# Two-layer transformer with gated-linear, latent and differential attention and an MLP

A Trainium2 kernel in Tile, and a series of changes to it. Each change is traced through the code, then its result is given.

The kernel runs two layers over 640 tokens; each layer computes three attention branches (gated linear, latent and differential), merges them and applies an MLP. `load_w` brings a weight in by DMA into a "raw" tile, ScalarE copies it to a high part and VectorE or GpSimd forms the low part, and TensorE multiplies with both parts into PSUM. Tiles come from pools with a fixed slot count per tag in `TAGS` and `PSB`; a PSUM name that the open pool does not list falls back to the tag "g". Generators such as `mla_keys` and the entries of `fillq` are advanced a few steps at a time between the attention steps of `mla_attend`, so that projections overlap with attention. Tile orders the engines from the reads and writes of each tile, while the code order fixes in which order the tiles of a tag get their slots.

## The inputs

The reference program's inputs, by name, type and shape:

~~~text
x_prompt: float32 [1, 128, 1024]
x_sample: float32 [1, 512, 1024]
state_gla: float32 [1, 2, 2, 4, 64, 128]
cache_mla_ckv: float32 [1, 2, 128, 256]
cache_mla_krope: float32 [1, 2, 128, 32]
cache_diff_k: float32 [1, 2, 128, 4, 2, 64]
cache_diff_v: float32 [1, 2, 128, 4, 128]
c: float32 [1, 1024]
c_ctx: float32 [1024]
w_mod: float32 [2, 1024, 6144]
b_mod: float32 [2, 6144]
g_norm1: float32 [2, 1024]
g_norm2: float32 [2, 1024]
w_in: float32 [2, 1024, 6848]
w_gla_a2: float32 [2, 2, 16, 256]
b_gla_a: float32 [2, 2, 256]
g_gla_out: float32 [2, 128]
g_mla_qa: float32 [2, 384]
g_mla_kva: float32 [2, 256]
w_mla_uq: float32 [2, 384, 768]
w_mla_uk: float32 [2, 256, 512]
w_mla_uv: float32 [2, 256, 512]
g_mla_q: float32 [2, 96]
g_mla_k: float32 [2, 96]
g_diff_q: float32 [2, 64]
g_diff_k: float32 [2, 64]
lam_qk: float32 [2, 4, 64]
g_diff_sub: float32 [2, 128]
w_o_gla: float32 [2, 512, 1024]
w_o_mla: float32 [2, 512, 1024]
w_o_diff: float32 [2, 512, 1024]
w_out: float32 [2, 1024, 1024]
w_mlp1: float32 [2, 1024, 4096]
w_mlp2: float32 [2, 4096, 1024]
~~~

## The kernel

This version passes the check below. Parts that the changes do not touch are left out, as marked.

~~~python
import math
from contextlib import ExitStack, contextmanager
import numpy as np
import concourse.bacc as bacc
import concourse.bass as bass
import concourse.tile as tile
from concourse import mybir
from concourse.bass_utils import run_bass_kernel_spmd
F32 = mybir.dt.float32
F32R = mybir.dt.float32r
I32 = mybir.dt.int32
U8 = mybir.dt.uint8
AF = mybir.ActivationFunctionType
ALU = mybir.AluOpType
AX = mybir.AxisListType
PSUM = bass.MemoryType.PSUM
DRAM = bass.MemoryType.DRAM
D = 1024
DEPTH = 2
NL = 512
NP = 128
T = NL + NP
EPS = 1e-6
GRID_W = 64
HALVES = ((0, 256), (256, 640))
PARTS = (((0, 256, 0),), ((256, 512, 0), (512, 640, 1)))
LEVELS = (64, 32, 16, 8, 4, 2)
VEC = 32
MB = (2, 4)
KN = 9
TAGS = {
    "wraw": ("w", 2), "whi": ("w", 3), "wlo": ("w", 3), "xraw": ("w2", 1), "xhi": ("w2", 3), "xlo": ("w2", 3), "hh": ("h", 8), "hl": ("h", 8),
    "sm_m": ("small", 4), "sm_b": ("small", 4), "sm_s0": ("small", 4), "sm_s1": ("small", 4), "sm_r": ("small", 4),
    "rowb": ("tab", 1), "tabmq": ("tab", 1), "tabmk": ("tab", 1), "lampr": ("tab", 1),
    "krn": ("tab", 1), "aan": ("tab", 1), "krg": ("tab", 1), "krc": ("tab", 1), "sskr": ("tab", 1),
    "nlam": ("tab", 1), "ghalf": ("tab", 1), "gsub": ("tab", 1), "gqk": ("tab", 1),
    "x": ("x", 8), "sqacc": ("nrm", 1), "sqt": ("nrm", 2), "nt": ("nrm", 3),
    "ya": ("gla", 2), "yb": ("yb", 2), "yc": ("dif", 4), "pd0": ("dif", 4), "pd1": ("dif", 2), "gth": ("gth", 3),
    "qdn": ("lat", 5), "kvn": ("lat", 5), "junk": ("lat", 1), "ckvc": ("lat", 1), "latp": ("lat", 2),
    "latq": ("latT", 6), "latk": ("latT", 4),
    "gla_q": ("gla", 1), "gla_k": ("gla", 1), "gla_es": ("gla", 1), "gla_p": ("gla", 10), "gla_v": ("gla", 5),
    "wa2": ("gla", 1), "aT": ("gla", 2), "gla_t0": ("gla", 2), "gla_t1": ("gla", 2),
    "gla_t2": ("gla", 2), "gla_A": ("gla", 2), "gla_o": ("gla", 2),
    **{f"gla_z{h}": ("gla", 1) for h in LEVELS},
    "mla_sq": ("mla", 1), "mla_v": ("mla", 6), "mla_kn": ("mla", KN), "mla_qn": ("mla", 5),
    "mla_pp": ("mla", 2), "mla_qh": ("mla", 2), "mla_ql": ("mla", 2), "mla_kh": ("mla", 2), "mla_kl": ("mla", 2),
    "pt": ("att", 4), "mla_th": ("mla", 2), "mla_tl": ("mla", 2), "mla_tmp": ("mla", 1), "mla_tmp2": ("mla", 1),
    "rt1_32": ("tab", 1), "rt2_32": ("tab", 1), "rt1_64": ("dif", 1), "rt2_64": ("dif", 1),
    "tabdq": ("dif", 1), "tabdk": ("dif", 1), "df_q": ("dif", 5), "df_k": ("dfr", 5), "df_v": ("dif", 10),
    "df_sq": ("dif", 1), "df_q0": ("dif", 2), "df_q1": ("dif", 2), "df_k0": ("dif", 2), "df_k1": ("dif", 2), "df_kl": ("dif", 2),
    "df_kc": ("dif", 2), "df_vc": ("dif", 2), "df_at": ("dif", 3), "df_pp0": ("dif", 1), "df_pp1": ("dif", 1),
    "df_atp": ("dif", 2), "df_ysq": ("dif", 1), "df_yn": ("dif", 2),
    "yin": ("mrg", 2), "yh": ("mrg", 4), "oyh": ("mrb", 4), "oyl": ("mrb", 4), "yl": ("mrg", 4), "th": ("mrg", 2), "mh": ("mo", 8), "ml": ("mo", 8),
    "xin": ("xin", 3), "mjunk": ("mj", 1), "condb": ("mj", 1), "modw": ("mj", 1), "mraw": ("st", MB[0]), "sraw": ("st", MB[1]), "maskf": ("st", 2), "mrow": ("st", 2), "uh": ("mlp", 8), "ul": ("mlp", 8), "relu": ("mlp", 3),
}
PSB = {"pn": {"g": 6, "n": 2}, "pgla": {"g": 2, "go": 4, "gt": 2}, "patt": {"g": 2, "f": 1, "sc": 2, "y": 1}}
ROW = 448
class Net:
    def __init__(self, nc, tc, a):
        self.nc, self.tc, self.a = nc, tc, a
    def S(self, shape, dt, name):
        pool, bufs = TAGS[name] if name in TAGS else ("small", 2)
        return self.pools[pool].tile(list(shape), dt, name=name, tag=name, bufs=bufs)
    def P(self, shape, name):
        if name not in PSB[self.psn]:
            name = "g"
        return self.ps.tile(list(shape), F32, name=name, tag=name, bufs=PSB[self.psn][name])
    def load_w(self, src, shape):
        nc = self.nc
        c = "wx"[self.turn % 2] if "w2" in self.open else "w"
        self.turn += 1
        raw = self.S(shape, F32, c + "raw")
        nc.sync.dma_start(raw, src)
        hi = self.S(shape, F32R, c + "hi")
        lo = self.S(shape, F32R, c + "lo")
        nc.scalar.copy(hi, raw)
        eng = nc.gpsimd if WP[self.phase][self.turn % 2] else nc.vector
        eng.tensor_tensor(lo, raw, hi.bitcast(F32), op=ALU.subtract)
        return hi, lo
# ... lines 80 to 89 left out
    def gemm_nat(self, out, ws, hs, t0):
        n = len(hs)
        for k in range(n):
            (wh, wl), (xh, xl) = ws[k], hs[k]
            self.mm3(out, xh[:, t0:t0 + 128], xl[:, t0:t0 + 128], wh, wl, k == 0, k == n - 1)
# ... lines 95 to 105 left out
    def split(self, src, n_free, hi, lo):
        nc = self.nc
        nc.scalar.copy(hi, src)
        nc.vector.tensor_tensor(lo, src, hi.bitcast(F32), op=ALU.subtract)
    def fill(self, n):
        while n > 0 and self.fillq:
            if next(self.fillq[0], self) is self:
                self.fillq.pop(0)
            else:
                n -= 1
    @staticmethod
    def drain(g):
        for _ in g:
            pass
    def consts(self):
        nc, a = self.nc, self.a
        C = lambda shape, name, dt=F32: self.cst.tile(list(shape), dt, name=name)
# ... lines 123 to 132 left out
    def consts2(self):
        nc, a = self.nc, self.a
        C = lambda shape, name, dt=F32: self.cst.tile(list(shape), dt, name=name)
# ... lines 136 to 144 left out
    def cond(self):
        nc = self.nc
        self.csil = self.cst.tile([128, 16], F32, name="csil")
# ... lines 148 to 204 left out
    def mod_some(self, n):
        for _ in range(n):
            if self.pending:
                self.mod_tile(*self.pending.pop(0))
    def stat_begin(self):
        self.sq = self.S([128, T], F32, "sqacc")
        self.sq_first = {0: True, 1: True}
# ... lines 212 to 221 left out
    def norm_begin(self):
        self.bc = {}
        self.h = [(self.S([128, T], F32R, "hh"), self.S([128, T], F32R, "hl")) for k in range(8)]
    def norm(self, l, which, xs, half):
        self.norm_scale(half)
        self.norm_apply(l, which, xs, half, range(8))
# ... lines 228 to 272 left out
    def rope_tables(self, which):
        nc = self.nc
        for nm, g0, n, o in which:
            cs = self.S([128, 4, 2, n], F32, f"tab{nm}")
            g = self.row[:, g0:g0 + n]
            nc.gpsimd.tensor_tensor(
                cs[:, :, 0], self.rope[:, :, o:o + n], g.unsqueeze(1).to_broadcast([128, 4, n]), op=ALU.mult)
            q = n // 4
            gs = g.rearrange("p (a b c) -> p a b c", a=2, b=2)
            for tt in range(4):
                sv = self.rope[:, tt, o + n:o + 2 * n].rearrange("p (a b c) -> p a b c", a=2, b=2)
                dv = cs[:, tt, 1].rearrange("p (a b c) -> p a b c", a=2, b=2)
                for b in range(2):
                    nc.gpsimd.tensor_tensor(dv[:, :, b], sv[:, :, b], gs[:, :, 1 - b], op=ALU.mult)
            self.tab[nm] = cs
    def rotate(self, out, x, tab, tt, grp, n, eng):
        cs = self.tab[tab]
        q = n // 4
        t1 = self.S([128, grp, n], F32, f"rt1_{n}")
        t2 = self.S([128, grp, n], F32, f"rt2_{n}")
        eng.tensor_tensor(t1, x, cs[:, tt, 0].unsqueeze(1).to_broadcast([128, grp, n]), op=ALU.mult)
        for b in range(2):
            for hf in range(2):
                i0 = hf * 2 * q + (1 - b) * q
                o0 = hf * 2 * q + b * q
                eng.tensor_tensor(
                    t2[:, :, o0:o0 + q], x[:, :, i0:i0 + q],
                    cs[:, tt, 1, o0:o0 + q].unsqueeze(1).to_broadcast([128, grp, q]), op=ALU.mult)
        eng.tensor_tensor(out, t1, t2, op=ALU.add)
    def proj_tail(self, l, h):
        nc = self.nc
        w = [self.load_w(self.a["wn2"][l, j], [128, 4, 192]) for j in range(2)]
        ws = [(w[k // 4][0][:, k % 4], w[k // 4][1][:, k % 4]) for k in range(8)]
        self.krn = self.S([128, 5, 32], F32, "krn")
# ... lines 307 to 315 left out
        nc.sync.dma_start(self.a["o_kr"][l], self.krn[:, 4])
    def proj_nat(self, l, idx, h, outs, tag=("g", "f")):
        nc = self.nc
        w = [self.load_w(self.a["wn"][l, idx, j], [128, 4, 256]) for j in range(2)]
        ws = [(w[k // 4][0][:, k % 4], w[k // 4][1][:, k % 4]) for k in range(8)]
        for tt in range(5):
            p = self.P([128, 512], tag[tt % len(tag)])
            self.gemm_nat(p[:, :256], ws, h, tt * 128)
            nc.scalar.copy(outs[tt], p[:, :256])
            yield
# ... lines 326 to 345 left out
    def gla_qk(self, l, h):
        nc = self.nc
        self.qd = self.S([128, 4, T], F32, "gla_q")
        self.kd = self.S([128, 4, T], F32, "gla_k")
        for hd in range(4):
            w = self.load_w(self.a["wfm"][l, hd], [128, 8, 128])
            ws = [(w[0][:, k], w[1][:, k]) for k in range(8)]
            for c0, c1 in HALVES:
                p = self.P([128, 512], QT[hd % 2])
                n = c1 - c0
                self.gemm(p[:, :n], ws, h, c0, c1)
                for r in (0, 64):
                    nc.scalar.mul(self.qd[r:r + 64, hd, c0:c1], p[0:64, :n], 0.125)
                    nc.vector.tensor_copy(self.kd[r:r + 64, hd, c0:c1], p[64:128, :n])
    def gla_r(self, l, h, js):
        nc = self.nc
        for j in js:
            w = self.load_w(self.a["wfm"][l, 4 + j], [128, 8, 128])
            ws = [(w[0][:, k], w[1][:, k]) for k in range(8)]
            for c0, c1 in HALVES:
# ... lines 366 to 373 left out
    def gla_prefix(self, l):
        nc = self.nc
        self.PI, self.PF = [], []
        for c in range(5):
            p = self.P([128, 4, 128], "gt")
            for hd in range(4):
                nc.tensor.matmul(p[:, hd], self.g[c][:, hd * 128:hd * 128 + 128], self.tri)
            pi = self.S([128, 4, 128], F32, "gla_p")
            pf = self.S([128, 4, 128], F32, "gla_p")
            nc.scalar.copy(pi, p)
            nc.gpsimd.memset(pf[64:128, :, 0:1], 0.0)
            nc.vector.tensor_copy(pf[0:64], p[0:64])
            nc.scalar.copy(pf[64:128, :, 1:128], p[64:128, :, 0:127])
            self.PI.append(pi)
            self.PF.append(pf)
    def gla_state(self, l):
        nc = self.nc
        st = self.S([128, 4, 4, 128], F32, "gla_es")
        st = [st[:, c] for c in range(4)]
        nc.sync.dma_start(st[0][0:64], self.a["state"][l, 0:64])
        nc.sync.dma_start(st[3][64:128], self.a["state"][l, 64:128])
        ds, et = {}, self.S([128, 5, 4], F32, "gla_et")
        for c in (4, 0, 3, 1, 2):
            pi, pf = self.PI[c], self.PF[c]
            tot = pi[:, :, 127:128]
            nc.scalar.activation(et[:, c], tot.rearrange("p a b -> p (a b)"), AF.Exp)
            ek = self.S([128, 4, 128], F32, "gla_t0")
            nc.gpsimd.tensor_tensor(ek[0:64], tot[0:64].to_broadcast([64, 4, 128]), pf[0:64], op=ALU.subtract)
            nc.scalar.activation(ek[0:64], ek[0:64], AF.Exp)
            nc.scalar.activation(ek[64:128], pf[64:128], AF.Exp)
            nc.vector.tensor_tensor(ek, ek, self.kd[:, :, c * 128:c * 128 + 128], op=ALU.mult)
            p = self.P([128, 4, 128], "gt")
            for hd in range(4):
                nc.tensor.transpose(p[:, hd], ek[:, hd], self.ident)
            kn = self.S([128, 4, 128], F32, "gla_t1")
            nc.scalar.copy(kn, p)
            p = self.P([128, 4, 128], "go")
            for hd in range(4):
                nc.tensor.matmul(p[:, hd], kn[:, hd], self.v[c][:, hd * 128:hd * 128 + 128])
            ds[c] = p
            if c == 4:
                d = self.S([128, 4, 128], F32, "gla_t2")
                nc.scalar.copy(d, p)
                nc.sync.dma_start(self.a["o_st"][l], d)
        for i in range(3):
            for r, c, n in ((0, i, i + 1), (64, 3 - i, 2 - i)):
                for hd in range(4):
                    nc.vector.scalar_tensor_tensor(
                        st[n][r:r + 64, hd], st[c][r:r + 64, hd], et[r:r + 64, c, hd:hd + 1],
                        ds[c][r:r + 64, hd], op0=ALU.mult, op1=ALU.add)
        self.st = st
    def gla_chunk(self, l, c):
# ... lines 426 to 429 left out
        A = self.S([128, 4, 128], F32, "gla_A")
        def lv(ap, h):
            return ap.rearrange("p a (n u h) -> p a n u h", u=2, h=h)
        for li, h in enumerate(LEVELS + (1,)):
# ... lines 434 to 452 left out
            if h > 1:
                nc.vector.tensor_tensor(kt, k, dt, op=ALU.mult)
            p = self.P([128, 4, 128], "go")
            for hd in range(4):
                nc.tensor.matmul(p[:, hd], kt[:, hd], qt[:, hd])
# ... lines 458 to 461 left out
        if c < 4:
# ... lines 463 to 467 left out
            nc.vector.tensor_tensor(ei, ei, q, op=ALU.mult)
        o = self.P([128, 4, 128], "go")
        for hd in range(4):
            nc.tensor.matmul(o[:, hd], A[:, hd], self.v[c][:, hd * 128:hd * 128 + 128], start=True, stop=(c == 4))
# ... lines 472 to 488 left out
    def gla_chunks(self, l):
        self.qz = {}
        for h in LEVELS:
            z = self.S([128, 4, 128], F32, f"gla_z{h}")
            zv = z.rearrange("p a (n u h) -> p a n u h", u=2, h=h)
            nc = self.nc
            nc.gpsimd.memset(zv[0:64, :, :, 0], 0.0)
            nc.gpsimd.memset(zv[64:128, :, :, 1], 0.0)
            self.qz[h] = z
        for c in range(5):
            self.gla_chunk(l, c)
            self.fill(FG)
    def mla_down(self, l, h):
        self.qdn = [self.S([128, 384], F32, "qdn") for t in range(5)]
        self.kvn = [self.S([128, 256], F32, "kvn") for t in range(5)]
        gens = [self.proj_tail(l, h), self.proj_nat(l, 2, h, self.kvn),
                self.proj_nat(l, 3, h, [q[:, 0:256] for q in self.qdn])]
        for g in gens:
            for _ in range(2):
                next(g)
        for g in gens:
            self.drain(g)
    def mla_latent(self, l):
        nc = self.nc
# ... lines 513 to 529 left out
        for i in range(5):
# ... lines 531 to 540 left out
            nc.scalar.mul(hi[:, 0:512], pv, g)
            nc.vector.scalar_tensor_tensor(
                lo[:, 0:512], pv, g, hi[:, 0:512].bitcast(F32), op0=ALU.mult, op1=ALU.subtract)
            p = self.P([128, 4, 128], "t")
            nc.tensor.transpose(p[:, 0], src[4][:, f * 128:f * 128 + 128], self.ident)
            o0 = 512
            if not isq:
                self.split(cc[:, f], 128, hi[:, 512:640], lo[:, 512:640])
                o0 = 640
            f32 = self.S([128, 128], F32, "latp")
            nc.scalar.mul(f32, p[:, 0], g)
            self.split(f32, 128, hi[:, o0:o0 + 128], lo[:, o0:o0 + 128])
            if isq:
                self.qdT.append((hi, lo))
            else:
                self.ckvT.append((hi, lo))
                nc.sync.dma_start(self.a["o_ckv"][l, :, f], f32)
        self.krg = self.S([128, 6, 32], F32, "krg")
        krc = self.S([128, 32], F32, "krc")
        nc.sync.dma_start(krc, self.a["krc"][l])
        j = self.S([128, 384], F32, "junk")
        nc.scalar.activation(j[:, :32], krc, AF.Square, accum_out=self.sskr[:, 4:5])
        gk = self.row[:, 160:192]
        for tt in range(4):
            self.rotate(self.krg[:, tt:tt + 1], self.krn[:, tt:tt + 1], "mk", tt, 1, 32, nc.gpsimd)
        nc.gpsimd.tensor_tensor(self.krg[:, 4], krc, gk, op=ALU.mult)
        nc.gpsimd.tensor_tensor(self.krg[:, 5], self.krn[:, 4], gk, op=ALU.mult)
    def mla_keys(self, l, grp):
        nc = self.nc
        wk = self.load_w(self.a["wuk"][l, grp], [128, 2, 256])
        wks = [(wk[0][:, k], wk[1][:, k]) for k in range(2)]
        qn, kn = [], []
        ssq = self.S([128, 5, 4], F32, "mla_ssq")
        ssk = self.S([128, 6, 4], F32, "mla_ssk")
        rk = self.S([128, 6, 4], F32, "mla_rk")
        rq = self.S([128, 5, 4], F32, "mla_rq")
        self.up[grp] = (qn, kn, rq)
        for kt in range(6):
            p = self.P([128, 512], "g")
            self.gemm_nat(p[:, 0:256], wks, self.ckvT, kt * 128)
            k = self.S([128, 4, 96], F32, "mla_kn")
            nc.scalar.copy(k[:, :, 0:64], p[:, 0:256].rearrange("p (a b) -> p a b", a=4))
            sq = self.S([128, 4, 96], F32, "mla_sq")
            if OA:
                nc.scalar.activation(sq[:, :, 0:64], p[:, 0:256].rearrange("p (a b) -> p a b", a=4), AF.Square)
            else:
                nc.gpsimd.tensor_tensor(sq[:, :, 0:64], k[:, :, 0:64], k[:, :, 0:64], op=ALU.mult)
            nc.vector.tensor_reduce(out=ssk[:, kt], in_=sq[:, :, 0:64], axis=AX.X, op=ALU.add)
            nc.vector.tensor_scalar(ssk[:, kt], ssk[:, kt], self.sskr[:, kt:kt + 1], None, op0=ALU.add)
            kn.append(k)
            yield
        self.rsqrt(rk.rearrange("p a b -> p (a b)"), ssk.rearrange("p a b -> p (a b)"), 1.0 / 96, 24)
        for kt in range(6):
            k = kn[kt]
            nc.vector.tensor_tensor(
                k[:, :, 0:64], k[:, :, 0:64],
                rk[:, kt].unsqueeze(2).to_broadcast([128, 4, 64]), op=ALU.mult)
            nc.gpsimd.tensor_tensor(
                k[:, :, 64:96], self.krg[:, kt:kt + 1].to_broadcast([128, 4, 32]),
                rk[:, kt].unsqueeze(2).to_broadcast([128, 4, 32]), op=ALU.mult)
        wq = [self.load_w(self.a["wuq"][l, grp, :, a:b], [128, b - a, 384]) for a, b in ((0, 2), (2, 3))]
        wqs = [(wq[k // 2][0][:, k % 2], wq[k // 2][1][:, k % 2]) for k in range(3)]
        for tt in range(5):
            p = self.P([128, 512], "g")
            self.gemm_nat(p[:, :384], wqs, self.qdT, tt * 128)
            q = self.S([128, 4, 96], F32, "mla_qn")
            nc.scalar.copy(q.rearrange("p a b -> p (a b)"), p[:, :384])
            sq = self.S([128, 4, 96], F32, "mla_sq")
            if OA:
                nc.scalar.activation(sq.rearrange("p a b -> p (a b)"), p[:, :384], AF.Square)
            else:
                nc.gpsimd.tensor_tensor(sq, q, q, op=ALU.mult)
            nc.vector.tensor_reduce(out=ssq[:, tt], in_=sq, axis=AX.X, op=ALU.add)
            if tt < 4:
                self.rotate(q[:, :, 64:96], q[:, :, 64:96], "mq", tt, 4, 32, nc.gpsimd if OR else nc.vector)
            else:
                nc.vector.tensor_tensor(
                    q[:, :, 64:96], q[:, :, 64:96],
                    self.row[:, 128:160].unsqueeze(1).to_broadcast([128, 4, 32]), op=ALU.mult)
            qn.append(q)
            yield
        self.rsqrt(rq.rearrange("p a b -> p (a b)"), ssq.rearrange("p a b -> p (a b)"), 1.0 / 96, 20)
        nc.vector.tensor_scalar(rq, rq, 96.0 ** -0.5, None, op0=ALU.mult)
    def mla_values(self, l, grp):
        nc = self.nc
        w = self.load_w(self.a["wuv"][l, grp], [128, 2, 256])
        ws = [(w[0][:, k], w[1][:, k]) for k in range(2)]
        self.vv = []
        for kt in range(6):
            p = self.P([128, 512], "g")
            self.gemm_nat(p[:, 0:256], ws, self.ckvT, kt * 128)
            v = self.S([128, 2, 4, 64], F32R, "mla_v")
            vi = p[:, 0:256].rearrange("p (a b c) -> p a b c", a=2, b=2)
            nc.scalar.copy(v[:, :, 0::3], vi)
            nc.vector.tensor_tensor(v[:, :, 1], vi[:, :, 0], v[:, :, 0].bitcast(F32), op=ALU.subtract)
            nc.vector.tensor_tensor(v[:, :, 2], vi[:, :, 1], v[:, :, 3].bitcast(F32), op=ALU.subtract)
            self.vv.append(v)
    def softmax(self, sc, rq, out, tag):
# ... lines 639 to 646 left out
        return s
    def mla_stack(self, grp, hd):
        nc, gqk = self.nc, self.gqk
        qn, kn, rq = self.up[grp]
        p = self.P([128, 512], "t")
        for tt in range(4):
# ... lines 653 to 673 left out
        return qh, ql, kh, kl
    def mla_scores(self, grp, hd, qp, stk):
        nc = self.nc
        qh, ql, kh, kl = stk
        rq = self.up[grp][2]
        pts = []
        for qt in (2 * qp, 2 * qp + 1):
# ... lines 681 to 701 left out
    def mla_values_dot(self, hd, qp, pts, pv):
# ... lines 703 to 705 left out
        for k0 in (0, 2, 4):
# ... lines 707 to 718 left out
            for i in range(nk):
# ... lines 720 to 722 left out
                nc.tensor.matmul(o, vw, tl[:, i * 256:i * 256 + 256], start=False, stop=(kt == 4))
    def mla_prompt(self, grp, hd, stk, pp):
        nc = self.nc
        qh, ql, kh, kl = stk
        sc = self.P([128, 512], "t")
        self.mm3(sc[:, 0:PW], qh[:, 512:640], ql[:, 512:640], kh[:, 768 - PW:768], kl[:, 768 - PW:768], True, True)
        s = self.softmax(sc[:, PW - 128:PW], self.up[grp][2][:, 4, hd:hd + 1], pp, 0)
        rs = self.S([128, 1], F32, "sm_r")
        nc.vector.reciprocal(rs, s)
        nc.vector.tensor_scalar(pp, pp, rs, None, op0=ALU.mult)
    def mla_prompt_dot(self, pr, pp, yb, o):
        nc = self.nc
        p = self.P([128, 512], "t")
        for e in range(2):
            nc.tensor.transpose(p[:, e * 128:e * 128 + 128], pp[:, e], self.ident)
        th = self.S([128, 512], F32R, "mla_th")
        tl = self.S([128, 512], F32R, "mla_tl")
        nc.scalar.copy(th[:, 0:256], p[:, 0:256])
        nc.vector.tensor_tensor(tl[:, 0:256], p[:, 0:256], th[:, 0:256].bitcast(F32), op=ALU.subtract)
        pv = self.P([128, 512], "t")
        for e in range(2):
            vw = self.vv[5][:, pr, 2 * e:2 * e + 2].rearrange("p a b -> p (a b)")
            ps = slice(e * 256, e * 256 + PV)
            nc.tensor.matmul(pv[:, ps], vw, th[:, e * (256 - PV):e * (256 - PV) + PV], start=True, stop=False)
            nc.tensor.matmul(pv[:, ps], vw, tl[:, e * (256 - PV):e * (256 - PV) + PV], start=False, stop=True)
        for e in range(2):
            main, oth = (0, 64) if e == 0 else (64, 0)
            cs = slice(e * (128 + PV), e * (128 + PV) + 128)
            tmp = self.S([128, 128], F32, "mla_tmp2")
            nc.scalar.copy(tmp[main:main + 64], pv[oth:oth + 64, cs])
            nc.vector.tensor_tensor(
                yb[main:main + 64, 512:640], pv[main:main + 64, cs], tmp[main:main + 64], op=ALU.add)
        nc.sync.dma_start(self.yd[1][:, o], yb)
    def mla_attend(self, l):
        nc = self.nc
        steps = [(g, hd, qp) for g in range(2) for hd in range(4) for qp in range(2)]
        stk = {(0, 0): self.mla_stack(0, 0)}
        pts = {0: self.mla_scores(0, 0, 0, stk[0, 0])}
        ups, later = self.mla_keys(l, 1), None
        for i, (g, hd, qp) in enumerate(steps):
            if qp == 0 and i + 2 < len(steps):
                n = steps[i + 2][:2]
                if n == (1, 0):
                    self.drain(ups)
                stk[n] = self.mla_stack(*n)
            if i + 1 < len(steps):
                n = steps[i + 1]
                pts[i + 1] = self.mla_scores(*n, stk[n[:2]])
            if hd % 2 == 0 and qp == 0:
                yb = self.S([128, T], F32, "yb")
                pp = self.S([128, 2, 128], F32, "mla_pp")
            if qp == 0:
                pv = self.P([128, 512], "y")
                self.mla_prompt(g, hd, stk[g, hd], pp[:, hd % 2])
            self.mla_values_dot(hd, qp, pts.pop(i), pv)
            if later:
                self.mla_prompt_dot(*later)
                later = None
            for _ in range(UR[i] if i < 8 else 0):
                next(ups, None)
            self.fill(UF[i] if i < 8 else FM[i % 2])
            if qp == 1:
                main, oth = (0, 64) if hd % 2 == 0 else (64, 0)
                tmp = self.S([128, 512], F32, "mla_tmp")
                nc.scalar.copy(tmp[main:main + 64], pv[oth:oth + 64])
                nc.vector.tensor_tensor(
                    yb[main:main + 64, 0:512], pv[main:main + 64], tmp[main:main + 64], op=ALU.add)
                if hd % 2:
                    later = (hd // 2, pp, yb, g * 2 + hd // 2)
                if hd % 2 and ((g, hd) == (0, 3) or i + 1 == len(steps)):
                    self.mla_prompt_dot(*later)
                    later = None
                if (g, hd) == (0, 3):
                    self.mla_values(l, 1)
    def diff_proj(self, l, ch, i, h):
        r = [self.S([128, 256], F32, f"df_{'qkv'[i]}") for t in range(5)]
        self.raw[ch, i] = r
        return self.proj_nat(l, 4 + ch * 3 + i, h, r, ("f",) if ch else ("g", "f"))
    def diff_prep(self, l, ch, i):
        nc = self.nc
        x = self.raw[ch, i]
        tab, g0 = (("dq", 0), ("dk", 64))[i]
        ss = self.S([128, 5, 4], F32, "df_ss")
        for tt in range(5):
            sq = self.S([128, 4, 64], F32, "df_sq")
            x4 = x[tt].rearrange("p (a b) -> p a b", a=4)
            if OD:
                nc.scalar.activation(sq, x4, AF.Square)
            else:
                nc.gpsimd.tensor_tensor(sq, x4, x4, op=ALU.mult)
            nc.vector.tensor_reduce(out=ss[:, tt], in_=sq, axis=AX.X, op=ALU.add)
        r = self.S([128, 5, 4], F32, "df_r")
# ... lines 815 to 921 left out
    def diff_attend(self, l, h):
# ... lines 923 to 930 left out
        def head(ch, hd):
            stk[ch, hd] = self.diff_heads(self.raw[ch, 0], self.raw[ch, 1], hd, kcs[ch])
            s0[ch, hd] = self.S([128, 4], F32, "df_s0")
        def scores(ch, hd, qp):
            return self.diff_scores(hd, qp, stk[ch, hd], self.rqd[ch], s0[ch, hd])
# ... lines 936 to 940 left out
        def store(ch, yc):
            for e in range(2):
                nc.sync.dma_start(self.yd[2][:, ch * 2 + e], yc[e])
        for i, (ch, hd, qp) in enumerate(steps):
# ... lines 945 to 961 left out
            if ch == 0:
                for _ in range(5):
                    next(nxt, None)
            self.fill(FD[ch])
            for f in later:
                f()
# ... lines 968 to 976 left out
        self.ftag = FT
        self.fill(FE)
        for f in later:
            f()
# ... lines 981 to 1013 left out
    def gates(self, l, b, m, h):
        w = self.load_w(self.a["wfm"][l, 8 + b * 8 + m], [128, 8, 128])
        ws = [(w[0][:, k], w[1][:, k]) for k in range(8)]
        res = []
# ... lines 1018 to 1022 left out
    def gates_early(self, l, b, h, ms):
        nc = self.nc
        for m in ms:
            self.early.add((b, m))
            w = self.load_w(self.a["wfm"][l, 8 + b * 8 + m], [128, 8, 128])
            ws = [(w[0][:, k], w[1][:, k]) for k in range(8)]
            for c0, c1 in HALVES:
# ... lines 1030 to 1048 left out
    def merge(self, l, b, h):
        nc = self.nc
        if b == 0:
            self.ys = {}
            self.drain(self.merge_in(0))
        ys = self.ys[b]
        nxt = self.merge_in(b + 1) if b < 2 else iter(())
# ... lines 1056 to 1059 left out
        for m in range(8):
# ... lines 1061 to 1063 left out
            else:
                for p, (c0, c1) in zip(self.gates(l, b, m, h), HALVES):
                    nc.scalar.activation(t[:, c0:c1], p[:, :c1 - c0], AF.Tanh, scale=0.5)
            wo = self.load_w(self.a["wo"][l, b, m], [128, 4, 128])
            ws = [(wo[0][:, k], wo[1][:, k]) for k in range(4)]
            if b == 2:
# ... lines 1070 to 1083 left out
            self.mod_some(int(ML[b][m]))
        self.drain(nxt)
        return outs
    def add_res(self, l, kind, m, half, p, src, dst, o=0):
# ... lines 1088 to 1092 left out
    def order(self, head, tail):
        out = [(m, i) for i in range(2) for m in range(head)]
        out += [(m, i) for m in range(head, 8 - tail) for i in range(2)]
        return out + [(m, i) for i in range(2) for m in range(8 - tail, 8)]
    def out_proj(self, l, ms, xsrc):
# ... lines 1098 to 1101 left out
        for m, i in self.order(0, SK[0]):
            if (m, i) == (8 - SK[0], 1):
                self.norm(l, 1, xs, 0)
            if m not in wts:
                w = self.load_w(self.a["wout"][l, m], [128, 8, 128])
                wts[m] = [(w[0][:, k], w[1][:, k]) for k in range(8)]
            c0, c1 = HALVES[i]
# ... lines 1109 to 1118 left out
    def mlp(self, l, xs, h, last):
        nc = self.nc
        for j in range(4):
            hid, wts = [None] * 8, {}
            for i, half in self.order(SK[1] if j == 0 else 0, 0):
                if i not in wts:
                    w = self.load_w(self.a["w1"][l, j * 8 + i], [128, 8, 128])
                    wts[i] = [(w[0][:, k], w[1][:, k]) for k in range(8)]
                    hid[i] = (self.S([128, T], F32R, "uh"), self.S([128, T], F32R, "ul"))
# ... lines 1128 to 1139 left out
            wts = {}
            if j == 3 and not last:
                self.stat_begin()
                self.norm_begin()
            for m, i in self.order(0, SK[2] if j == 3 and not last else 0):
                if j == 3 and not last and (m, i) == (8 - SK[2], 1):
                    self.norm(l + 1, 0, xs, 0)
                if m not in wts:
                    w = self.load_w(self.a["w2"][l, j, m], [128, 8, 128])
                    wts[m] = [(w[0][:, k], w[1][:, k]) for k in range(8)]
                c0, c1 = HALVES[i]
# ... lines 1151 to 1153 left out
                if i and j < 3:
                    self.mod_some(1)
                if j == 3 and not last:
                    self.stat_add(xs[m], i)
                if j == 3:
                    dst = self.a["o_x"][:, m] if last else self.xs_dram[:, m]
                    nc.sync.dma_start(dst[:, c0:c1], xs[m][:, c0:c1])
        if not last:
            self.norm(l + 1, 0, xs, 1)
    @contextmanager
    def pool(self, *names, side=None, space=None):
        with ExitStack() as st:
            kw = {} if space is None else {"space": space}
            for n in names:
                p = st.enter_context(self.tc.tile_pool(name=n, bufs=1, side=side, reuse_waits="tile", **kw))
                self.pools[n] = p
                self.open.add(n)
                st.callback(self.open.discard, n)
            yield p
    def psum(self, name):
        st = ExitStack()
        self.ps = st.enter_context(self.pool(name, space=PSUM))
        self.psn = name
        return st
    def run(self):
        nc, tc, a = self.nc, self.tc, self.a
        self.pools, self.open, self.turn, self.phase = {}, set(), 0, 0
        with ExitStack() as top:
            op = top.enter_context
            self.cst = op(tc.tile_pool(name="cst", bufs=1))
            dr = op(tc.tile_pool(name="dr", bufs=1, space=DRAM))
            op(self.pool("small", "tab", "w", "h"))
            self.xs_dram = dr.tile([128, 8, T], F32, name="xs_dram")
            self.gd = [dr.tile([128, 8, T], F32, name=f"gd{b}") for b in range(3)]
            self.yr = dr.tile([128, 4, T], F32, name="yr")
            self.yd = [dr.tile([128, 4, T], F32, name=f"yd{b}") for b in range(3)]
# ... lines 1190 to 1224 left out
    def layer(self, l, h, w2, ps):
        nc, tc, a = self.nc, self.tc, self.a
        self.tables(l)
        self.ghalf = self.S([128, 1], F32, "ghalf")
        nc.vector.tensor_scalar(self.ghalf, self.vec[:, l, 16:17], 0.5, None, op0=ALU.mult)
        self.gsub = self.S([128, 1], F32, "gsub")
        nc.vector.tensor_scalar(self.gsub, self.vec[:, l, 24:25], 1.0 - self.lam_init, None, op0=ALU.mult)
        self.gqk = self.S([96, 1], F32, "gqk")
        nc.vector.tensor_tensor(self.gqk, self.vec[0:96, l, 22:23], self.vec[0:96, l, 23:24], op=ALU.mult)
        self.ftag = "ff"
        self.mid, self.fillq, self.early, self.up, self.raw, self.rqd = False, [], set(), {}, {}, {}
        fl, lat, latT, mla = ExitStack(), ExitStack(), ExitStack(), ExitStack()
        fl.enter_context(self.pool("gth"))
        latT.enter_context(self.pool("latT"))
        lat.enter_context(self.pool("lat"))
        self.fillq.append(self.gla_r(l, h, range(4)))
        self.fillq.append(self.gates_early(l, 0, h, range(8)))
        self.fillq.append(self.gates_early(l, 1, h, range(8)))
        self.fillq.append(self.gates_early(l, 2, h, range(8)))
        self.phase = 0
        self.mla_down(l, h)
        self.phase = 1
        self.fill(4)
        self.mla_latent(l)
        lat.close()
        w2.close()
        mla.enter_context(self.pool("yb", "att", "mla"))
        self.fill(1)
        self.drain(self.mla_keys(l, 0))
        self.fill(1)
        self.mla_values(l, 0)
        self.fill(2)
        ps.close()
        ps = self.psum("patt")
        self.mla_attend(l)
        for st in (mla, latT, ps):
            st.close()
        self.phase = 2
        dfr, gla, dif = ExitStack(), ExitStack(), ExitStack()
        dfr.enter_context(self.pool("dfr", side="right"))
        gla.enter_context(self.pool("gla"))
        ps = self.psum("pgla")
        self.gla_gates(l)
        self.gla_qk(l, h)
        self.v = [self.S([128, 512], F32, "gla_v") for t in range(5)]
        for i in range(2):
            self.drain(self.proj_nat(l, i, h, [v[:, i * 256:i * 256 + 256] for v in self.v], VT))
        self.gla_prefix(l)
        self.gla_state(l)
        self.fill(2)
        self.gla_chunks(l)
        self.drain(self.diff_proj(l, 0, 1, h))
        for st in (gla, ps):
            st.close()
        self.phase = 3
        dif.enter_context(self.pool("dif"))
        ps = self.psum("patt")
        self.rope_tables((("dq", 0, 64, 0), ("dk", 64, 64, 0)))
        self.drain(self.diff_proj(l, 0, 0, h))
        self.diff_prep(l, 0, 1)
        self.diff_prep(l, 0, 0)
        self.drain(self.diff_proj(l, 0, 2, h))
        nc.sync.dma_start(self.a["o_dv"][l, :, 0:256], self.raw[0, 2][4])
        self.fill(2)
        self.diff_attend(l, h)
        while self.mid:
            self.fill(1)
        for g in self.fillq:
            g.close()
        for st in (dif, ps, dfr):
            st.close()
        fl.close()
        pm = self.psum("pn")
        self.phase = 4
        w2 = ExitStack()
        xp, mo, nrm, xin, mrg, mrb = (ExitStack() for _ in range(6))
        self.pending = [(l, i) for i in range(16, 48)] if l == 0 else []
        if l + 1 < DEPTH:
            self.pending += [(l + 1, i) for i in range(48)]
        if self.pending:
            w2.enter_context(self.pool("mj", side="right"))
        xp.enter_context(self.pool("x"))
        nrm.enter_context(self.pool("nrm"))
        mrg.enter_context(self.pool("mrg", side="right"))
        mrb.enter_context(self.pool("mrb"))
        if self.pending:
# ... lines 1311 to 1316 left out
        mrg.close()
        self.phase = 5
        w2.enter_context(self.pool("w2", side="right"))
        xin.enter_context(self.pool("xin"))
        xs = self.out_proj(l, ms, (lambda m: a["x"][:, m]) if l == 0 else (lambda m: self.xs_dram[:, m]))
        xin.close()
        mo.close()
        self.phase = 6
        with self.pool("mlp"):
            self.mlp(l, xs, self.h, l + 1 == DEPTH)
# ... lines 1327 to 1351 left out
def _ktile(w, n):
    *b, k, m = w.shape
    return np.moveaxis(w.reshape(*b, k // 128, 128, m), -3, -2)
# ... lines 1355 to 1359 left out
def _layout(i):
# ... lines 1361 to 1388 left out
    uq = g["w_mla_uq"].reshape(DEPTH, 3, 128, 2, 384)
    d["wuq"] = np.ascontiguousarray(uq.transpose(0, 3, 2, 1, 4))
    uk = g["w_mla_uk"].reshape(DEPTH, 2, 128, 2, 256)
    uv = g["w_mla_uv"].reshape(DEPTH, 2, 128, 2, 256)
# ... lines 1393 to 1400 left out
    vec = np.zeros((128, DEPTH, VEC), f)
    vec[:, :, 0:8] = g["g_norm1"].reshape(DEPTH, 8, 128).transpose(2, 0, 1)
    vec[:, :, 8:16] = g["g_norm2"].reshape(DEPTH, 8, 128).transpose(2, 0, 1)
    vec[:, :, 16] = g["g_gla_out"].T
    vec[:, :, 17:20] = g["g_mla_qa"].reshape(DEPTH, 3, 128).transpose(2, 0, 1)
    vec[:, :, 20:22] = g["g_mla_kva"].reshape(DEPTH, 2, 128).transpose(2, 0, 1)
    vec[:, :, 22:24] = 1.0
    vec[0:64, :, 22] = g["g_mla_q"][:, 0:64].T
    vec[0:64, :, 23] = g["g_mla_k"][:, 0:64].T
    vec[:, :, 24] = g["g_diff_sub"].T
    d["vec"] = vec
    d["row"] = np.ascontiguousarray(np.concatenate(
        [g["g_diff_q"], g["g_diff_k"], g["g_mla_q"][:, 64:], g["g_mla_k"][:, 64:],
         g["lam_qk"].reshape(DEPTH, 256)], 1))
    st = g["state_gla"][0]
    d["state"] = np.ascontiguousarray(st.transpose(0, 1, 3, 2, 4).reshape(DEPTH, 128, 4, 128))
    d["ckvc"] = np.ascontiguousarray(g["cache_mla_ckv"][0].transpose(0, 2, 1).reshape(DEPTH, 2, 128, 128).transpose(0, 2, 1, 3))
    d["krc"] = np.ascontiguousarray(g["cache_mla_krope"][0])
    kd = g["cache_diff_k"][0].reshape(DEPTH, 128, 4, 128)
    d["kdc"] = np.ascontiguousarray(kd.transpose(0, 3, 2, 1))
    d["vdc"] = np.ascontiguousarray(g["cache_diff_v"][0].reshape(DEPTH, 128, 512))
    d["ident"] = np.eye(128, dtype=f)
    d["tri"] = np.triu(np.full((128, 128), 1.0 / 16.0, f))
    d["mask"] = _level_masks()
    d["rope"] = _rope_tables()
    return d
OA, OB, PW, PV = 1, 1, 256, 256
MI, MJ = 0, 1
MG = 4
SO = (((0, 1),), (0,), ((1, 1), (1, 0)))
OD = 1
UR = (0,0,0,3,4,4,0,0)
OR = 0
KE = (1, 1)
UF = (1,1,1,0,0,0,1,1)
QT, VT, FT = ("g", "go"), ("g", "go"), "fg"
FM, FG, FD, FE = (1, 1), 3, (0, 2), 1
ML = ("11111111", "01010101", "11110000", "22220000")
WP = ((1, 1), (0, 0), (0, 0), (0, 0), (0, 0), (0, 0), (0, 0))
SK = (4, 6, 4)
TCKW = {}
_OUTS = {
    "o_x": (128, 8, T), "o_st": (DEPTH, 128, 4, 128), "o_ckv": (DEPTH, 128, 2, 128),
    "o_kr": (DEPTH, 128, 32), "o_dk": (DEPTH, 128, 512), "o_dv": (DEPTH, 128, 512),
}
def _build(nc, tc, a):
    Net(nc, tc, a).run()
def _unlayout(r):
    x = r["o_x"].transpose(1, 0, 2).reshape(D, T).T
    st = r["o_st"].reshape(DEPTH, 2, 64, 4, 128).transpose(0, 1, 3, 2, 4)[None]
    ckv = r["o_ckv"].transpose(0, 3, 2, 1).reshape(1, DEPTH, 128, 256)
    return (
        np.ascontiguousarray(x[NL:])[None], np.ascontiguousarray(x[:NL])[None], np.ascontiguousarray(st),
        np.ascontiguousarray(ckv), r["o_kr"][None], r["o_dk"].reshape(1, DEPTH, 128, 4, 2, 64),
        r["o_dv"].reshape(1, DEPTH, 128, 4, 128))
def kernel(**inputs):
    d = _layout(inputs)
    nc = bacc.Bacc("TRN2", target_bir_lowering=False, num_devices=1)
    a = {}
    for k, v in d.items():
        a[k] = nc.dram_tensor(k, v.shape, mybir.dt.from_np(v.dtype), kind="ExternalInput").ap()
    for k, s in _OUTS.items():
        a[k] = nc.dram_tensor(k, s, F32, kind="ExternalOutput").ap()
    with tile.TileContext(nc) as tc:
        _build(nc, tc, a)
    r = run_bass_kernel_spmd(nc, [d], core_ids=[0]).results[0]
    return _unlayout(r)
~~~

## The check

Each version is built for the chip and then run in the instruction-level simulator with its race detector on. The run must end, and the outputs must be finite and agree with the reference within bounds. A version can fail by a data race (a PSUM bank conflict among them), a semaphore race, a deadlock, NaN or inf, wrong values, a read of memory that it has not written, or a refusal by the build. The simulator fills memory that was never written with NaN and refuses most reads of bytes that still belong to an earlier tile. Tile gives a tile its slot at its first write; tiles of one tag take their slots in the order in which the code first writes them, while other ready work may be reordered; a deadlock over slots is found when the kernel is built.

## Change 1, to the kernel above

This one passes the check and is taken as given; some later changes start from it.

~~~diff
--- before.py
+++ after.py
@@ -778,9 +778,11 @@
             if later:
                 self.mla_prompt_dot(*later)
                 later = None
-            for _ in range(UR[i] if i < 8 else 0):
+            n = UR[i] if i < 8 else 0
+            for _ in range(n):
                 next(ups, None)
-            self.fill(UF[i] if i < 8 else FM[i % 2])
+            if not n:
+                self.fill(FM[i % 2])
             if qp == 1:
                 main, oth = (0, 64) if hd % 2 == 0 else (64, 0)
                 tmp = self.S([128, 512], F32, "mla_tmp")
~~~

## Change 2, on top of change 1

~~~diff
--- before.py
+++ after.py
@@ -27,7 +27,6 @@
 LEVELS = (64, 32, 16, 8, 4, 2)
 VEC = 32
 MB = (2, 4)
-KN = 9
 TAGS = {
     "wraw": ("w", 2), "whi": ("w", 3), "wlo": ("w", 3), "xraw": ("w2", 1), "xhi": ("w2", 3), "xlo": ("w2", 3), "hh": ("h", 8), "hl": ("h", 8),
     "sm_m": ("small", 4), "sm_b": ("small", 4), "sm_s0": ("small", 4), "sm_s1": ("small", 4), "sm_r": ("small", 4),
@@ -42,7 +41,7 @@
     "wa2": ("gla", 1), "aT": ("gla", 2), "gla_t0": ("gla", 2), "gla_t1": ("gla", 2),
     "gla_t2": ("gla", 2), "gla_A": ("gla", 2), "gla_o": ("gla", 2),
     **{f"gla_z{h}": ("gla", 1) for h in LEVELS},
-    "mla_sq": ("mla", 1), "mla_v": ("mla", 6), "mla_kn": ("mla", KN), "mla_qn": ("mla", 5),
+    "mla_sq": ("mla", 1), "mla_v": ("mla", 6), "mla_kn": ("mla", 6), "mla_qn": ("mla", 5),
     "mla_pp": ("mla", 2), "mla_qh": ("mla", 2), "mla_ql": ("mla", 2), "mla_kh": ("mla", 2), "mla_kl": ("mla", 2),
     "pt": ("att", 4), "mla_th": ("mla", 2), "mla_tl": ("mla", 2), "mla_tmp": ("mla", 1), "mla_tmp2": ("mla", 1),
     "rt1_32": ("tab", 1), "rt2_32": ("tab", 1), "rt1_64": ("dif", 1), "rt2_64": ("dif", 1),
@@ -569,6 +568,8 @@
         nc = self.nc
         wk = self.load_w(self.a["wuk"][l, grp], [128, 2, 256])
         wks = [(wk[0][:, k], wk[1][:, k]) for k in range(2)]
+        wq = [self.load_w(self.a["wuq"][l, grp, :, a:b], [128, b - a, 384]) for a, b in ((0, 2), (2, 3))]
+        wqs = [(wq[k // 2][0][:, k % 2], wq[k // 2][1][:, k % 2]) for k in range(3)]
         qn, kn = [], []
         ssq = self.S([128, 5, 4], F32, "mla_ssq")
         ssk = self.S([128, 6, 4], F32, "mla_ssk")
@@ -598,8 +599,6 @@
             nc.gpsimd.tensor_tensor(
                 k[:, :, 64:96], self.krg[:, kt:kt + 1].to_broadcast([128, 4, 32]),
                 rk[:, kt].unsqueeze(2).to_broadcast([128, 4, 32]), op=ALU.mult)
-        wq = [self.load_w(self.a["wuq"][l, grp, :, a:b], [128, b - a, 384]) for a, b in ((0, 2), (2, 3))]
-        wqs = [(wq[k // 2][0][:, k % 2], wq[k // 2][1][:, k % 2]) for k in range(3)]
         for tt in range(5):
             p = self.P([128, 512], "g")
             self.gemm_nat(p[:, :384], wqs, self.qdT, tt * 128)
@@ -1431,10 +1430,9 @@
 MG = 4
 SO = (((0, 1),), (0,), ((1, 1), (1, 0)))
 OD = 1
-UR = (0,0,0,3,4,4,0,0)
+UR = (0, 0, 0, 0, 6, 5, 1, 0)
 OR = 0
 KE = (1, 1)
-UF = (1,1,1,0,0,0,1,1)
 QT, VT, FT = ("g", "go"), ("g", "go"), "fg"
 FM, FG, FD, FE = (1, 1), 3, (0, 2), 1
 ML = ("11111111", "01010101", "11110000", "22220000")
~~~

The change gives `mla_kn` six slots, loads `wq` beside `wk` at the start of `mla_keys`, and moves the `UR` counts to later steps. Two things are to be checked: whether the `whi` and `wlo` slots can serve `wk`, both `wq` tiles and any weight a suspended `fillq` generator holds, and whether `mla_stack(0, 3)` is issued before group 1 first writes `mla_kn`.

With `w2` closed, each `load_w` takes one of three `whi` and one of three `wlo` slots. `mla_keys` now writes `wk`, then two `wq` tiles. `fill` advances only `self.fillq[0]`, whose printed generators bind one `w` at a time, so a suspended one adds at most a fourth. The last of the four in write order is the second `wq` tile, read only after the six `kt` products. Those products read `wk` and not `wq`, so `wk` is released and its slot passes on.

`mla_stack(0, 0)` stands before the loop; heads 1, 2 and 3 are stacked at the top of steps 0, 2 and 4. The first nonzero count is `UR[4]`, 6, which runs lower in step 4. `mla_stack`'s tag "t" falls back to "g", and its "g" tiles thus precede those of group 1 in write order. All readers of the six group 0 `mla_kn` tiles are issued ahead of the first group 1 write and wait on nothing behind them. The 6 + 5 calls cover the 11 yields, and `self.drain(ups)` at step 6 runs the tail before `mla_stack(1, 0)`.

Verdict: it passes the check.

Result: the version passed the check.

## Change 3, on top of change 1

~~~diff
--- before.py
+++ after.py
@@ -27,7 +27,6 @@
 LEVELS = (64, 32, 16, 8, 4, 2)
 VEC = 32
 MB = (2, 4)
-KN = 9
 TAGS = {
     "wraw": ("w", 2), "whi": ("w", 3), "wlo": ("w", 3), "xraw": ("w2", 1), "xhi": ("w2", 3), "xlo": ("w2", 3), "hh": ("h", 8), "hl": ("h", 8),
     "sm_m": ("small", 4), "sm_b": ("small", 4), "sm_s0": ("small", 4), "sm_s1": ("small", 4), "sm_r": ("small", 4),
@@ -42,7 +41,7 @@
     "wa2": ("gla", 1), "aT": ("gla", 2), "gla_t0": ("gla", 2), "gla_t1": ("gla", 2),
     "gla_t2": ("gla", 2), "gla_A": ("gla", 2), "gla_o": ("gla", 2),
     **{f"gla_z{h}": ("gla", 1) for h in LEVELS},
-    "mla_sq": ("mla", 1), "mla_v": ("mla", 6), "mla_kn": ("mla", KN), "mla_qn": ("mla", 5),
+    "mla_sq": ("mla", 1), "mla_v": ("mla", 6), "mla_kn": ("mla", 6), "mla_qn": ("mla", 5),
     "mla_pp": ("mla", 2), "mla_qh": ("mla", 2), "mla_ql": ("mla", 2), "mla_kh": ("mla", 2), "mla_kl": ("mla", 2),
     "pt": ("att", 4), "mla_th": ("mla", 2), "mla_tl": ("mla", 2), "mla_tmp": ("mla", 1), "mla_tmp2": ("mla", 1),
     "rt1_32": ("tab", 1), "rt2_32": ("tab", 1), "rt1_64": ("dif", 1), "rt2_64": ("dif", 1),
@@ -569,6 +568,8 @@
         nc = self.nc
         wk = self.load_w(self.a["wuk"][l, grp], [128, 2, 256])
         wks = [(wk[0][:, k], wk[1][:, k]) for k in range(2)]
+        wq = [self.load_w(self.a["wuq"][l, grp, :, a:b], [128, b - a, 384]) for a, b in ((0, 2), (2, 3))]
+        wqs = [(wq[k // 2][0][:, k % 2], wq[k // 2][1][:, k % 2]) for k in range(3)]
         qn, kn = [], []
         ssq = self.S([128, 5, 4], F32, "mla_ssq")
         ssk = self.S([128, 6, 4], F32, "mla_ssk")
@@ -598,8 +599,6 @@
             nc.gpsimd.tensor_tensor(
                 k[:, :, 64:96], self.krg[:, kt:kt + 1].to_broadcast([128, 4, 32]),
                 rk[:, kt].unsqueeze(2).to_broadcast([128, 4, 32]), op=ALU.mult)
-        wq = [self.load_w(self.a["wuq"][l, grp, :, a:b], [128, b - a, 384]) for a, b in ((0, 2), (2, 3))]
-        wqs = [(wq[k // 2][0][:, k % 2], wq[k // 2][1][:, k % 2]) for k in range(3)]
         for tt in range(5):
             p = self.P([128, 512], "g")
             self.gemm_nat(p[:, :384], wqs, self.qdT, tt * 128)
~~~

The change gives `mla_kn` six slots and loads both `wq` tiles beside `wk` at the start of `mla_keys`, with `UR` kept. Two things are to be checked: whether each group 1 `mla_kn` write can get a slot without waiting on work queued behind it, and whether three `whi` and `wlo` slots suffice while `wk` and both `wq` tiles are live.

`UR[3]` is 3, so step 3 issues `kt` 0, 1 and 2 of group 1. The six `mla_kn` slots hold the group 0 tiles, each `[128, 4, 96]` with all four heads. `mla_stack` unpacks `kn` per head and builds keys of 768 columns, six tiles of 128, so every group 0 tile stays until `mla_stack(0, 3)`, which is issued at step 4.

That stack asks for tag "t", which `PSB["patt"]` lacks, so it takes "g", with 2 slots. In write order the "g" tiles of `kt` 0, 1 and 2 come first. `kt` 0 and 1 fill both slots, and each is freed only after its `nc.scalar.copy(k[:, :, 0:64], ...)`, which needs an `mla_kn` slot. `kt` 2 waits for "g" and the stack waits behind it. The copies wait for the stack and the stack waits for the copies.

Beside the one weight that a suspended `fillq` generator holds until its own later product, `wk` and both `wq` tiles need all three `whi` and `wlo` slots. Their remaining products are stuck behind "g", so none is released and the next `load_w` also waits: a consequence, not the cause. The build deadlocks.

Verdict: it deadlocks.

Result: the version deadlocked.

~~~text
DeadlockException: Deadlock detected!
Tile aan_15658 (needed by I-15659, InstMemset from kernel.py::307) is waiting for a slot of tag 'aan' (without tag= or offset=, a tile's tag is its name) of pool 'tab' (bufs=1); all of that tag's slots are held by aan_535.
Tile ghalf_15620 (needed by I-15621, InstTensorScalarPtr from kernel.py::1230) is waiting for a slot of tag 'ghalf' (without tag= or offset=, a tile's tag is its name) of pool 'tab' (bufs=1); all of that tag's slots are held by ghalf_497.
Tile gsub_15622 (needed by I-15623, InstTensorScalarPtr from kernel.py::1232) is waiting for a slot of tag 'gsub' (without tag= or offset=, a tile's tag is its name) of pool 'tab' (bufs=1); all of that tag's slots are held by gsub_499.
[cut]
~~~

## Change 4, on top of change 2

~~~diff
--- before.py
+++ after.py
@@ -1254,13 +1254,12 @@
         self.drain(self.mla_keys(l, 0))
         self.fill(1)
         self.mla_values(l, 0)
-        self.fill(2)
+        self.fill(1)
         ps.close()
         ps = self.psum("patt")
         self.mla_attend(l)
         for st in (mla, latT, ps):
             st.close()
-        self.phase = 2
         dfr, gla, dif = ExitStack(), ExitStack(), ExitStack()
         dfr.enter_context(self.pool("dfr", side="right"))
         gla.enter_context(self.pool("gla"))
@@ -1269,15 +1268,14 @@
         self.gla_qk(l, h)
         self.v = [self.S([128, 512], F32, "gla_v") for t in range(5)]
         for i in range(2):
-            self.drain(self.proj_nat(l, i, h, [v[:, i * 256:i * 256 + 256] for v in self.v], VT))
+            self.drain(self.proj_nat(l, i, h, [v[:, i * 256:i * 256 + 256] for v in self.v], ("g", "go")))
         self.gla_prefix(l)
         self.gla_state(l)
-        self.fill(2)
+        self.fill(3)
         self.gla_chunks(l)
         self.drain(self.diff_proj(l, 0, 1, h))
         for st in (gla, ps):
             st.close()
-        self.phase = 3
         dif.enter_context(self.pool("dif"))
         ps = self.psum("patt")
         self.rope_tables((("dq", 0, 64, 0), ("dk", 64, 64, 0)))
~~~

The change moves one fill step from before `mla_attend` to after `gla_state`, drops the phase 2 and 3 assignments, and writes `VT` out as a literal. Two things are to be checked: whether the `WP` row selected by the phase that remains suits the later `load_w` calls, and whether weights held by suspended `fillq` generators leave enough `whi` and `wlo` slots at the shifted positions.

`WP` is `((1, 1), (0, 0), (0, 0), (0, 0), ...)`. The phase stays 1 until `self.phase = 4`, and rows 1, 2 and 3 are all `(0, 0)`. In `load_w`, `WP[self.phase][self.turn % 2]` is therefore 0 at either parity, and `nc.vector` forms the low part just as rows 2 and 3 would have it. `VT` is `("g", "go")`, so the literal names the same PSUM tags.

Up to `gla_chunks` the fills number 4 + 1 + 1 + 1 + 13 + 3 = 23; the version it starts from has 4 + 1 + 1 + 2 + 13 + 2 = 23. Between the two places the queue is one step behind, and its suspended front generator holds at most one weight. `proj_nat` keeps two more: 3 of 3 slots. `gla_qk` and `mla_values` keep one. `mla_keys` keeps three, a fourth in all; the tile that waits is the second `wq`, and `wk` leaves after six `kt` products that read neither `wq` nor the generator's weight. Every load gets a slot from work that does not wait for it.

Verdict: it passes the check.

Result: the version passed the check.

## Change 5, to the kernel above

~~~diff
--- before.py
+++ after.py
@@ -27,7 +27,6 @@
 LEVELS = (64, 32, 16, 8, 4, 2)
 VEC = 32
 MB = (2, 4)
-KN = 9
 TAGS = {
     "wraw": ("w", 2), "whi": ("w", 3), "wlo": ("w", 3), "xraw": ("w2", 1), "xhi": ("w2", 3), "xlo": ("w2", 3), "hh": ("h", 8), "hl": ("h", 8),
     "sm_m": ("small", 4), "sm_b": ("small", 4), "sm_s0": ("small", 4), "sm_s1": ("small", 4), "sm_r": ("small", 4),
@@ -42,7 +41,7 @@
     "wa2": ("gla", 1), "aT": ("gla", 2), "gla_t0": ("gla", 2), "gla_t1": ("gla", 2),
     "gla_t2": ("gla", 2), "gla_A": ("gla", 2), "gla_o": ("gla", 2),
     **{f"gla_z{h}": ("gla", 1) for h in LEVELS},
-    "mla_sq": ("mla", 1), "mla_v": ("mla", 6), "mla_kn": ("mla", KN), "mla_qn": ("mla", 5),
+    "mla_sq": ("mla", 1), "mla_v": ("mla", 6), "mla_kn": ("mla", 6), "mla_qn": ("mla", 5),
     "mla_pp": ("mla", 2), "mla_qh": ("mla", 2), "mla_ql": ("mla", 2), "mla_kh": ("mla", 2), "mla_kl": ("mla", 2),
     "pt": ("att", 4), "mla_th": ("mla", 2), "mla_tl": ("mla", 2), "mla_tmp": ("mla", 1), "mla_tmp2": ("mla", 1),
     "rt1_32": ("tab", 1), "rt2_32": ("tab", 1), "rt1_64": ("dif", 1), "rt2_64": ("dif", 1),
~~~

The change removes the constant `KN` and sets the slot count of `mla_kn` to six instead of nine. Two things are to be checked: whether the group 0 `mla_kn` tiles can be released in time for the group 1 writes that `UR` places in `mla_attend`, and whether the "g" PSUM tiles that `mla_keys` holds can be freed without a later `mla_stack`.

`mla_keys(l, 0)` fills all six `mla_kn` slots, one per `kt`. `mla_stack` is what later unpacks `kn`, once per head, and its keys span 768 columns, six tiles of 128. The stacks of heads 1, 2 and 3 are issued at steps 0, 2 and 4 of `mla_attend`, so the group 0 tiles stay until `mla_stack(0, 3)` at step 4. `UR[3]` is 3: `kt` 0, 1 and 2 of group 1 are issued at step 3, three tiles beyond the six slots, and their writes wait for code behind them.

In "patt" the tag "g" has 2 slots. The products of `kt` 0 and 1 take both, and neither is freed until `nc.scalar.copy(k[:, :, 0:64], ...)` has read it, a copy that waits for `mla_kn`. `kt` 2 is next in line for "g". `mla_stack` asks for "t", which `PSB["patt"]` lacks, and so falls back to "g" behind `kt` 2. The stack needs "g", "g" needs the copies, the copies need `mla_kn`, and `mla_kn` needs the stack: the circle is closed and the build deadlocks.

Verdict: it deadlocks.

Result: the version deadlocked.

~~~text
DeadlockException: Deadlock detected!
Tile aan_15658 (needed by I-15659, InstMemset from kernel.py::307) is waiting for a slot of tag 'aan' (without tag= or offset=, a tile's tag is its name) of pool 'tab' (bufs=1); all of that tag's slots are held by aan_535.
Tile ghalf_15620 (needed by I-15621, InstTensorScalarPtr from kernel.py::1228) is waiting for a slot of tag 'ghalf' (without tag= or offset=, a tile's tag is its name) of pool 'tab' (bufs=1); all of that tag's slots are held by ghalf_497.
Tile gsub_15622 (needed by I-15623, InstTensorScalarPtr from kernel.py::1230) is waiting for a slot of tag 'gsub' (without tag= or offset=, a tile's tag is its name) of pool 'tab' (bufs=1); all of that tag's slots are held by gsub_499.
[cut]
~~~
